# Two-layer decoder trunk: convolution, attention, gated linear attention, gMLP, feed-forward

A Trainium2 kernel in raw Bass, and a series of changes to it. Each change is traced through the code, then its result is given.

The kernel runs `DEPTH` = 2 layers inside a hardware loop on every engine, with the activations resident in SBUF. The sync engine streams weight blocks into a `raw` ring of `RING` = 4 slots; the scalar engine writes a high part `w_hi`, the vector or Pool engine a low part `w_lo`, and the tensor engine sums three products per unit of a block in PSUM. Convolution, windowed attention, gated linear attention and gMLP mixing are written as generators that are interleaved with this stream. Their results feed the branch, output and feed-forward projections, which are drained alternately from banks 0 and 1. All order across engines comes from explicit counting semaphores, most of whose targets grow with the layer index.

## The inputs

The reference program's inputs, by name, type and shape:

~~~text
x_prompt: float32 [1, 256, 1024]
x_sample: float32 [8, 4, 1024]
state_gla: float32 [2, 8, 4, 64, 128]
state_conv: float32 [2, 8, 30, 512]
cache_swa_k: float32 [2, 8, 128, 2, 64]
cache_swa_v: float32 [2, 8, 128, 2, 64]
norm1_g: float32 [2, 1024]
w_in: float32 [2, 1024, 4368]
b_in: float32 [2, 4368]
w_alpha2: float32 [2, 16, 256]
b_alpha: float32 [2, 256]
gla_norm_g: float32 [2, 128]
gmlp_ln_g: float32 [2, 512]
gmlp_ln_b: float32 [2, 512]
w_spatial: float32 [2, 4, 128, 128]
b_spatial: float32 [2, 4, 128]
conv_w: float32 [2, 31, 512]
conv_b: float32 [2, 512]
conv_ln_g: float32 [2, 512]
conv_ln_b: float32 [2, 512]
q_norm_g: float32 [2, 64]
k_norm_g: float32 [2, 64]
sinks: float32 [2, 8]
w_gate: float32 [2, 1024, 4096]
b_gate: float32 [2, 4096]
w_branch: float32 [2, 4, 512, 1024]
w_out: float32 [2, 1024, 1024]
norm2_g: float32 [2, 1024]
w_gate_up: float32 [2, 1024, 5632]
w_down: float32 [2, 2816, 1024]
~~~

## The kernel

This version passes the check below. Parts that the changes do not touch are left out, as marked.

~~~python
import math
from contextlib import ExitStack
import concourse.bass as bass
import numpy as np
from concourse import mybir
DEPTH, D_MODEL, SEQ, DEC_B, DEC_T, PAST = 2, 1024, 256, 8, 4, 2048
WIN, HD, CONV_K, CONV_W = 128, 64, 31, 512
FFN = 2816
IN_COLS = 4368
P = 128
TS = DEC_B * DEC_T
T = SEQ + TS
KC = D_MODEL // P
HC = FFN // P
NSEG = SEQ // 64
HIST = CONV_K - 1
EXT = DEC_T + HIST
NEG = -1.0e30
C_A, C_G, D_Q, D_K, D_V, A_Q, A_K, A_V, A_R, B_U, B_V = 0, 4, 8, 12, 13, 14, 16, 18, 22, 26, 30
NZ = 34
HALVED = (D_K, D_V)
RING = 4
UNIT = P
SLOT = KC * UNIT
DOWN_UNITS = (6, 8, 8)
# ... lines 26 to 31 left out
BLOCKS = DN0 + 3 * KC
TZ, TG = 0, NZ
TB = TG + 4 * KC
TO = TB + 4 * KC
TU = TO + KC
TD = TU + 2 * HC
TILES = TD + KC
PER_BANK = TILES // 2
POOL_BLOCKS = BR0
DVE_BLOCKS = BLOCKS - POOL_BLOCKS
# ... lines 42 to 48 left out
PARAMS = _cols
# ... lines 50 to 55 left out
CONSTS = _cols
STEP = dict(
# ... lines 58 to 62 left out
CONV_AHEAD, CONV_BETWEEN = 10, 2
DVE_LINKS = 161
ACT_LINKS = 3
STORES_PER_LAYER = 9
def z_blocks():
    for t in range(NZ):
        if t in HALVED:
            yield t, 0, 4
            yield t, 4, 4
        else:
            yield t, 0, 8
def trunk_program(nc, dram):
    f32, f32r = mybir.dt.float32, mybir.dt.float32r
    ACT, ALU, AX = mybir.ActivationFunctionType, mybir.AluOpType, mybir.AxisListType
    ctx = ExitStack()
    with ctx:
        def sb(name, cols, dt=f32):
            return ctx.enter_context(nc.sbuf_tensor(name, [P, *cols], dt))
        def sem(name):
            return ctx.enter_context(nc.semaphore(name))
# ... lines 83 to 112 left out
        ps = ctx.enter_context(nc.psum_tensor("ps", [P, 8, 512], f32))
        def p(name, i=0, n=1):
            at = PARAM_AT[name] + i
            return prm[:, at:at + n]
        def c(name, n=None, i=0):
            at = CONST_AT[name] + i
            return cst[:, at:at + (n or P)]
# ... lines 120 to 148 left out
        def taps_of(k):
            a = hist_s[:, k, :, 0:DEC_T]
            return bass.AP(tensor=a.tensor, offset=a.offset, ap=[*a.ap, [1, CONV_K]])
# ... lines 152 to 171 left out
        def E(name):
            if name not in ev:
                ev[name] = sem(name)
            return ev[name]
        def reached(place):
            def at(step):
                while place[0] < STEP[step]:
                    yield
            return at
        block = ctx.enter_context(nc.Block())
        def block_done_at(l, b):
            return l * BLOCKS + (b + 1 + RING)
        def slot_free_at(l, b):
            return l * BLOCKS + (b + 1)
        def wait_lo(eng, l, b, dyn=0, pool=None):
            if (b < POOL_BLOCKS) if pool is None else pool:
                eng.wait_ge(lo_pool, l * POOL_BLOCKS + (b + 1) + dyn)
            else:
                eng.wait_ge(lo_dve, l * DVE_BLOCKS + (b - POOL_BLOCKS + 1 + RING) + dyn)
        def drained_at(l, t):
            return l * PER_BANK + (t // 2 + 2)
        def x_part_at(l, k):
            return l * (5 * KC) + (k + 1)
        @block.sync
        def _(sp):
            sp.dma_start(x[:, :, :], dram["x"].rearrange("p (c t) -> p c t", t=T)).then_inc(x_in, 16)
            sp.dma_start(cst[:, :], dram["consts"]).then_inc(const_in, 16)
            def row(name, i):
                return dram[name][bass.ds(sp.snap(i), 1)].rearrange("a p n -> (a p) n")
            def load(src, n_wait, b, l, dyn, units, layer_free=None):
                s = b % RING
                if b < RING:
                    sp.wait_ge(lo_dve, l * DVE_BLOCKS + (b + 1))
                else:
                    wait_lo(sp, l, b - RING, dyn, n_wait)
                if layer_free is not None:
                    sp.wait_ge(E("layer_free"), layer_free)
                sp.dma_start(raw[:, s, 0:units * UNIT], src).then_inc(raw_in[s], 16)
            with sp.Fori(0, DEPTH) as l:
                l1 = sp.snap(l + 1)
                sp.dma_start(prm[:, :], row("params", l)).then_inc(prm_in, 16)
                sp.dma_start(w_lr[:, :, :], row("w_lr", l).rearrange("p (c n) -> p c n", n=16)).then_inc(prm_in, 16)
                for b in range(RING):
                    load(row("w_z", l * NZ + b), True, b, l, 0, 8)
                sp.dma_start(w_a2[0:16, :], row("w_a2", l)).then_inc(prm_in, 16)
                sp.dma_start(w_sp[:, :, :], row("w_sp", l).rearrange("p (g t) -> p g t", g=4)).then_inc(prm_in, 16)
                sp.dma_start(b_sp[:, :, :], row("b_sp", l).rearrange("p (g t) -> p g t", g=4)).then_inc(prm_in, 16)
                sp.dma_start(hist_s[:, :, :, 0:HIST],
                             row("conv_hist", l).rearrange("p (c b t) -> p c b t", c=4, b=DEC_B))\
                    .then_inc(hist_in, 16)
                sp.dma_start(k_hist, row("k_hist", l)).then_inc(kv_in, 16)
                sp.dma_start(kv[:, 1024:2048], row("v_hist", l)).then_inc(kv_in, 16)
                for old, new in (("cache_k", "k_sample"), ("cache_v", "v_sample")):
                    sp.dma_start(dram[new][bass.ds(l, 1)].rearrange("a b t n -> (a b) t n")[:, 0:WIN - DEC_T, :],
                                 dram[old][bass.ds(l, 1)].rearrange("a b t n -> (a b) t n")[:, DEC_T:WIN, :])\
                        .then_inc(cached, 16)
                for b, (t, u, n) in enumerate(z_blocks()):
                    if b >= RING:
# ... lines 230 to 240 left out
                sp.wait_ge(E("gv_done"), l1)
                sp.dma_start(row("gmlp_v", l).rearrange("p (c t) -> p c t", c=4), z[:, B_V:B_V + 4, SEQ:T]).then_inc(stored, 16)
                sp.wait_ge(E("state_done"), l1)
                sp.dma_start(row("gla_prompt", l), state[:, :, :].rearrange("p a v -> p (a v)")).then_inc(stored, 16)
                sp.wait_ge(E("state_s_done"), l1)
                sp.dma_start(row("gla_sample", l), kv[:, :]).then_inc(stored, 16)
                sp.wait_ge(E("conv_h"), l1)
                sp.dma_start(row("conv_prompt", l).rearrange("p (c t) -> p c t", c=4), hist_p[:, :, SEQ:SEQ + HIST]).then_inc(stored, 16)
                sp.dma_start(row("conv_sample", l), hist_s[:, :, :, :].rearrange("p c b t -> p (c b t)")).then_inc(stored, 16)
                sp.wait_ge(E("qk_done"), l1)
                sp.dma_start(row("k_prompt", l), z[:, D_K, WIN:SEQ]).then_inc(stored, 16)
                sp.dma_start(row("v_prompt", l), z[:, D_V, WIN:SEQ]).then_inc(stored, 16)
                sp.wait_ge(E("tok_copied"), l1)
                for i, new in enumerate(("v_sample", "k_sample")):
                    sp.dma_start(dram[new][bass.ds(l, 1)].rearrange("a b t n -> (a b) t n")[:, WIN - DEC_T:WIN, :],
                                 vs[0:TS, i, :]).then_inc(stored, 16)
                with sp.Fori(0, 2 * HC // RING) as i:
                    for s in range(RING):
                        n = sp.snap(l * 44 + i * RING + s)
                        load(row("w_up", n), False, U0 + s, l, i * RING, 8)
                for d in range(KC):
                    at = 0
                    for q, n in enumerate(DOWN_UNITS):
                        free = d == KC - 1 and q == 2
                        load(row("w_down", l * KC + d)[:, at * UNIT:(at + n) * UNIT], None, DN0 + 3 * d + q, l, 0, n,
                             l1 if free else None)
                        at += n
            sp.wait_ge(bank_free[0], (DEPTH - 1) * PER_BANK + (TILES - 2) // 2 + 2)
            sp.wait_ge(bank_free[1], (DEPTH - 1) * PER_BANK + (TILES - 1) // 2 + 2)
            sp.dma_start(dram["y"].rearrange("p (c t) -> p c t", t=T), x[:, :, :]).then_inc(y_out, 16)
            sp.wait_ge(y_out, 16)
        @block.tensor
        def _(pe):
            place = [0]
            at = reached(place)
            def split_mm(out, slot, u, rh, rl, start, stop):
                wh = w_hi[:, slot, u * UNIT:(u + 1) * UNIT]
                wl = w_lo[:, slot, u * UNIT:(u + 1) * UNIT]
                pe.matmul(out, wh, rh, start=start, stop=False)
                pe.matmul(out, wh, rl, start=False, stop=False)
                return pe.matmul(out, wl, rh, start=False, stop=stop)
            def bank_wait(l, t, dyn=0):
                pe.wait_ge(bank_free[t % 2], l * PER_BANK + (t // 2 + 1) + dyn)
            def sum_chunks(bank, src, n, event, wait_each=None):
                for k in range(n):
                    if wait_each:
                        wait_each(k)
                    mm = pe.matmul(ps[:, bank, 0:T], c("ones"), src[:, k, :], start=k == 0, stop=k == n - 1)
                mm.then_inc(E(event), 1)
            def mixers(l, l1):
# ... lines 291 to 305 left out
                pe.transpose(ps[0:TS, 7, 2 * P:3 * P], z[:, D_V, SEQ:T], c("ident"))
                pe.transpose(ps[0:TS, 7, 3 * P:4 * P], z[:, D_K, SEQ:T], c("ident")).then_inc(E("tok_turned"), 1)
                for kvh in range(2):
                    r = slice(64 * kvh, 64 * kvh + 64)
# ... lines 310 to 333 left out
                pe.wait_ge(E("probs1_copied"), l1)
                for kvh in range(2):
                    r = slice(64 * kvh, 64 * kvh + 64)
                    pe.matmul(ps[r, 2, :], vt[:, 0, r], prob0_t[:, 512 * kvh:512 * kvh + 512], start=True, stop=True)
                    for a in range(2):
                        mm = pe.matmul(ps[r, 3, :], vt[:, a, r], prob1_t[:, a, 512 * kvh:512 * kvh + 512],
                                       start=a == 0, stop=a == 1)
                mm.then_inc(E("prompt_pv"), 1)
                pe.wait_ge(kv_in, l1 * 32)
                pe.wait_ge(E("q_smp"), l1)
                for kvh in range(2):
                    r = slice(64 * kvh, 64 * kvh + 64)
                    for half in range(2):
                        mm = pe.matmul(ps[:, 4 + 2 * kvh + half, :], q_smp[r, :], k_hist[r, half * 512:half * 512 + 512],
                                       start=True, stop=True)
                mm.then_inc(E("smp_hist"), 1)
                yield from at("smp_new")
                pe.wait_ge(E("prompt_od"), l1)
                for kvh in range(2):
# ... lines 353 to 379 left out
                for k in range(2):
                    mm = pe.matmul(ps[:, 4 + k, 0:T], w_a2[0:16, k * P:(k + 1) * P], lr[0:16, :], start=True, stop=True)
                mm.then_inc(E("decay_in"), 1)
                pe.wait_ge(E("smp_od"), l1)
                for h in range(4):
# ... lines 385 to 390 left out
                pe.wait_ge(E("v_copied"), l1)
                pe.wait_ge(E("k_last_done"), l1)
                for a in range(2):
                    for k in range(2):
                        pe.transpose(ps[:, 6, (2 * a + k) * P:(2 * a + k + 1) * P], z[:, A_K + k, a * P:(a + 1) * P],
                                     c("ident"))
                for k in range(2):
                    mm = pe.transpose(ps[0:TS, 7, k * P:(k + 1) * P], z[:, A_K + k, SEQ:T], c("ident"))
                mm.then_inc(E("k_turned"), 1)
                for par in range(2):
                    r = slice(64 * par, 64 * par + 64)
                    for hp in range(2):
                        for ch in range(NSEG):
                            o = slice(64 * (ch % 2), 64 * (ch % 2) + 64)
                            col = (hp * 2 + ch // 2) * 64
                            tok = slice(ch * 64, ch * 64 + 64)
                            pe.matmul(ps[o, 4 + par, col:col + 64], k_neg[r, hp, tok], qz[r, 2 * hp + par, tok],
                                      start=True, stop=True)
                        mm = pe.matmul(ps[0:TS, 4 + par, 256 + hp * TS:256 + hp * TS + TS], k_neg[r, hp, SEQ:T],
                                       qz[r, 2 * hp + par, SEQ:T], start=True, stop=True)
                mm.then_inc(E("att_in"), 1)
                yield from at("chunks")
                pe.wait_ge(E("att_done"), l1)
                pe.wait_ge(E("k_copied"), l1)
                for ch in range(NSEG):
                    a, rows = ch // 2, slice(64 * (ch % 2), 64 * (ch % 2) + 64)
                    for k in range(2):
                        mm = pe.matmul(ps[:, 4 + ch % 2, k * 256:k * 256 + 256], k_tok[rows, a, k * P:(k + 1) * P],
                                       v_tok[rows, a, k * 256:k * 256 + 256], start=True, stop=True)
                    mm.then_inc(E("update"), 1)
                    if ch >= 1:
# ... lines 422 to 433 left out
                              start=True, stop=False, skip_group_check=True)
                    for b in range(DEC_B):
                        cols = slice(h * TS + DEC_T * b, h * TS + DEC_T * b + DEC_T)
                        mm = pe.matmul(ps[:, 6, cols], s_smp[:, b, h // 2, :],
                                       qz[:, h, SEQ + DEC_T * b:SEQ + DEC_T * b + DEC_T], start=False,
                                       stop=b == DEC_B - 1, skip_group_check=True)
                mm.then_inc(E("smp_out"), 1)
                yield from at("smp_update")
                pe.wait_ge(E("k_own_done"), l1)
                pe.wait_ge(E("state_done"), l1)
                for b in range(DEC_B):
                    if b >= 2:
                        pe.wait_ge(E("smp_added"), l * DEC_B + b - 1)
                    for k in range(2):
                        mm = pe.matmul(ps[:, 4 + b % 2, k * 256:k * 256 + 256], k_own[0:TS, b, k * P:(k + 1) * P],
                                       v_tok_s[0:TS, k * 256:k * 256 + 256], start=True, stop=True)
                    mm.then_inc(E("smp_update"), 1)
                yield from at("gla_sums")
                pe.wait_ge(E("gla_sq"), l1)
# ... lines 453 to 573 left out
        def _(act):
            place = [0]
            at = reached(place)
            chain = [0]
            def link(ins, l):
                ins.then_inc(act_link, 1)
                chain[0] += 1
                act.wait_ge(act_link, l * ACT_LINKS + chain[0])
            def split(l, b, dyn=0, dyn_slot=0):
                s = b % RING
                act.wait_ge(raw_in[s], l * (16 * (BLOCKS // RING)) + 16 * (b // RING + 1) + dyn_slot)
                act.wait_ge(blocks_done, slot_free_at(l, b) + dyn)
                act.activation(w_hi[:, s, :], raw[:, s, :], ACT.Copy).then_inc(hi_done, 1)
            def drain(l, b, t, out, bias):
                act.wait_ge(blocks_done, block_done_at(l, b))
                act.activation(out, ps[:, t % 2, 0:T], ACT.Identity, bias=bias).then_inc(bank_free[t % 2], 1)
            def mixers(l, l1):
                yield from at("c_gate")
# ... lines 592 to 596 left out
                act.wait_ge(E("conv_samples"), l1)
                act.activation(sq5, z[:, D_Q:D_Q + 5, :], ACT.Square).then_inc(E("qk_sq"), 1)
                yield from at("qk_rstd")
                act.wait_ge(E("qk_inv"), l1)
                act.activation(r5, r5, ACT.Sqrt).then_inc(E("qk_rstd"), 1)
                yield from at("tok_copied")
                act.wait_ge(E("tok_turned"), l1)
                act.activation(vt[:, :, :].rearrange("p a n -> p (a n)"), ps[:, 7, 0:2 * P], ACT.Copy)
                act.activation(vs[0:TS, :, :].rearrange("p a n -> p (a n)"), ps[0:TS, 7, 2 * P:4 * P], ACT.Copy)\
                    .then_inc(E("tok_copied"), 1)
                act.activation(q_smp[:, :].rearrange("p (j t) -> p j t", j=4), z[:, D_Q:D_Q + 4, SEQ:T], ACT.Copy)\
                    .then_inc(E("q_smp"), 1)
                yield from at("exp0")
                for blk, src, sums in ((0, prob0, "exp0"), (1, prob1, "exp1")):
                    act.wait_ge(E(f"shift{blk}"), l1)
                    for h in range(8):
                        ins = act.activation(src[:, h, :], src[:, h, :], ACT.Exp, bias=small[:, 1, 8 * blk + h:8 * blk + h + 1],
                                             accum_out=small[:, 3, 8 * blk + h:8 * blk + h + 1])
                    ins = act.activation(small[:, 2, 8 * blk:8 * blk + 8], small[:, 2, 8 * blk:8 * blk + 8], ACT.Exp)
                    ins.then_inc(E(sums), 1)
                yield from at("probs_copied")
                act.wait_ge(E("probs0_turned"), l1)
                act.activation(prob0_t, ps[:, 2:4, :], ACT.Copy)
                act.wait_ge(E("probs1_turned"), l1)
                act.activation(prob_t[:, 1024:3072], ps[:, 4:8, :], ACT.Copy).then_inc(E("probs1_copied"), 1)
                yield from at("prompt_od")
                act.wait_ge(E("prompt_pv"), l1)
# ... lines 624 to 641 left out
                    .then_inc(E("probs_s_copied"), 1)
                yield from at("smp_od")
                act.wait_ge(E("smp_pv"), l1)
                act.activation(z[:, D_Q:D_Q + 4, SEQ:T], ps[:, 3, 0:P].rearrange("p (j q) -> p j q", j=4), ACT.Copy)\
                    .then_inc(E("smp_od"), 1)
                act.dma_start(kv[:, :], dram["state"][bass.ds(l, 1)].rearrange("a p n -> (a p) n")).then_inc(state_in, 16)
                yield from at("decay_log")
                act.wait_ge(E("decay_in"), l1)
                for k in range(2):
                    ins = act.activation(e_last[:, k, :], ps[:, 4 + k, 0:T], ACT.Identity, bias=p("b_alpha", k))
                ins.then_inc(E("decay_y"), 1)
                act.wait_ge(E("decay_y"), l1)
                link(act.activation(e_pos, e_last, ACT.Abs), l)
                link(act.activation(e_pos, e_pos, ACT.Exp, scale=-1.0), l)
                act.activation(e_pos, e_pos, ACT.Ln, bias=1.0).then_inc(E("decay_log"), 1)
                act.wait_ge(E("v_turned"), l1)
                act.activation(v_tok, ps[:, 6:8, :], ACT.Copy)
                act.activation(v_tok_s[0:TS, :], ps[0:TS, 2, :], ACT.Copy).then_inc(E("v_copied"), 1)
                yield from at("decay_exp")
                act.wait_ge(E("decay_sum"), l1)
                act.activation(e_pos, bcum, ACT.Exp, scale=1.0 / 16).then_inc(E("e_pos_done"), 1)
                act.activation(k_neg, bcum, ACT.Exp, scale=-1.0 / 16).then_inc(E("e_neg_done"), 1)
                act.wait_ge(E("last_diff"), l1)
                act.activation(e_last, e_last, ACT.Exp, scale=1.0 / 16).then_inc(E("e_last_done"), 1)
                yield from at("k_copied")
                act.wait_ge(E("k_turned"), l1)
                act.activation(k_tok, ps[:, 6, :].rearrange("p (a n) -> p a n", a=2), ACT.Copy)
                act.activation(k_tok_s[0:TS, :], ps[0:TS, 7, 0:2 * P], ACT.Copy).then_inc(E("k_copied"), 1)
                yield from at("gla_o")
                for a in range(2):
# ... lines 672 to 694 left out
                act.activation(gv_tok, ps[:, 2:4, :], ACT.Copy)
                act.activation(gv_tok_s[0:TS, :], ps[0:TS, 6, :], ACT.Copy).then_inc(E("gv_copied"), 1)
                yield from at("cv_sq")
                act.wait_ge(E("cv_centred"), l1)
# ... lines 699 to 707 left out
                ins.then_inc(E("c_out"), 1)
            def input_part(l, k, src):
                act.activation(x_hi[:, k_slot(k), :], src, ACT.Copy).then_inc(xh_done, 1)
            def norm(l, l1, which, count):
                for k in range(KC):
                    act.activation(xn[:, k, :], x[:, k, :], ACT.Square).then_inc(E(f"n{which}_sq"), 1)
                act.wait_ge(E(f"n{which}_inv"), l1)
                act.activation(rs[:, :], rs[:, :], ACT.Sqrt).then_inc(E(f"n{which}_rstd"), 1)
                for k in range(KC):
                    act.wait_ge(xn_done, l * (2 * KC) + (which - 1) * KC + k + 1)
                    input_part(l, count + k, xn[:, k, :])
            act.wait_ge(x_in, 16)
            with act.Fori(0, DEPTH) as l:
# ... lines 721 to 746 left out
                for _ in mix:
                    pass
                act.wait_ge(blocks_done, block_done_at(l, BR0 - 1))
                act.wait_ge(bank_free[0], drained_at(l, TB - 2))
                act.wait_ge(bank_free[1], drained_at(l, TB - 1))
                branch_in = ((A_R, "a_out"), (B_U, "b_out"), (C_A, "c_out"), (D_Q, "smp_od"))
                for i in range(4):
                    tile, event = branch_in[i]
                    act.wait_ge(E(event), l1)
                    for k in range(4):
                        if i >= 2 and k == 0:
                            act.wait_ge(blocks_done, block_done_at(l, BR0 + 4 * (i - 2) + 3))
                        input_part(l, KC + 4 * i + k, z[:, tile + k, :])
                    if i == 0:
# ... lines 761 to 768 left out
                for k in range(KC):
                    if k == 4:
                        act.wait_ge(blocks_done, block_done_at(l, BR0 + 15))
                    act.wait_ge(summed, l * (3 * KC) + (2 * KC + k + 1))
                    input_part(l, 3 * KC + k, gate[:, k, :])
                for t in range(KC):
                    split(l, O0 + t + 3)
                for k in range(2):
                    act.wait_ge(bank_free[k], drained_at(l, TO + KC - 2 + k))
                act.wait_ge(stored, l1 * (16 * STORES_PER_LAYER))
                norm(l, l1, 2, 4 * KC)
                with act.Fori(0, 2 * HC // RING) as i:
                    n = act.snap(i * RING)
                    for s in range(RING):
                        bb = U0 + s + 3
                        split(l, bb, n, i * 16)
                        if s % 2 == 0:
                            act.wait_ge(hid_free, l * HC + (s // 2 + 1) + i * 2)
                            act.wait_ge(blocks_done, block_done_at(l, U0 + s) + n)
                            act.activation(gate_s[:, s // 2, :], ps[:, 0, 0:T], ACT.Silu).then_inc(bank_free[0], 1)
# ... lines 789 to 794 left out
                assert chain[0] == ACT_LINKS, chain[0]
        def branch_blocks(dve, split, l, i):
            for b in range(4):
                split(l, BR0 + 4 * i + b + 3)
                dve.wait_ge(blocks_done, block_done_at(l, BR0 + 4 * i + b))
                if b == 0:
                    dve.wait_ge(E("gates_done"), l * 4 + i + 1)
                for d in range(2):
                    t = 8 * i + 2 * b + d
                    dve.tensor_tensor(gate[:, t, :], ps[:, t % 2, 0:T], gate[:, t, :], ALU.mult).then_inc(bank_free[t % 2], 1)
        @block.vector
        def _(dve):
            chain = [0]
            def link(ins, l):
                ins.then_inc(dve_link, 1)
                chain[0] += 1
                dve.wait_ge(dve_link, l * DVE_LINKS + chain[0])
            def split(l, b, dyn=0):
                if b >= POOL_BLOCKS:
                    s = b % RING
                    dve.wait_ge(hi_done, l * BLOCKS + (b + 1) + dyn)
                    dve.tensor_tensor(w_lo[:, s, :], raw[:, s, :], w_hi[:, s, :].bitcast(f32), ALU.subtract)\
                        .then_inc(lo_dve, 1)
            def input_part(l, k, src):
                dve.wait_ge(xh_done, x_part_at(l, k))
                dve.tensor_tensor(x_lo[:, k_slot(k), :], src, x_hi[:, k_slot(k), :].bitcast(f32), ALU.subtract)\
                    .then_inc(xl_done, 1)
            def inverse(l, l1, sums, n, out, event, eps):
                link(dve.tensor_scalar(out, sums, 1.0 / n, eps, ALU.mult, ALU.add), l)
                dve.reciprocal(out, out).then_inc(E(event), 1)
            def norm(l, l1, which, count):
                dve.wait_ge(E(f"n{which}_sums"), l1)
                inverse(l, l1, ps[:, 7, 0:T], D_MODEL, rs[:, :], f"n{which}_inv", 1e-6)
                dve.wait_ge(E(f"n{which}_rstd"), l1)
                for k in range(KC):
                    dve.scalar_tensor_tensor(out=xn[:, k, :], in0=x[:, k, :], scalar=p(f"norm{which}", k), in1=rs[:, :],
                                             op0=ALU.mult, op1=ALU.mult).then_inc(xn_done, 1)
                for k in range(KC):
                    input_part(l, count + k, xn[:, k, :])
            def bcast(ap, n):
                return ap.unsqueeze(1).to_broadcast([P, n, ap.shape[1]])
# ... lines 836 to 876 left out
            def layer_norm(l, l1, tile, mean_bank, var_bank, name):
                t4 = z[:, tile:tile + 4, :]
                dve.wait_ge(E(f"{name}_mean"), l1)
                dve.scalar_tensor_tensor(out=t4, in0=bcast(ps[:, mean_bank, 0:T], 4), scalar=-1.0 / 512, in1=t4,
                                         op0=ALU.mult, op1=ALU.add).then_inc(E(f"{name}_centred"), 1)
                yield
                dve.wait_ge(E(f"{name}_var"), l1)
                inverse(l, l1, ps[:, var_bank, 0:T], 512, rs[:, :], f"{name}_inv", 1e-5)
                yield
                dve.wait_ge(E(f"{name}_rstd"), l1)
                dve.tensor_tensor(t4, t4, bcast(rs[:, :], 4), ALU.mult).then_inc(E(f"{name}_scaled"), 1)
            def softmax_in(l, l1, cols, event):
                link(dve.tensor_tensor(small[:, 0, cols], small[:, 0, cols], p("sink", 0, 18)[:, cols], ALU.max), l)
                dve.tensor_scalar(small[:, 1, cols], small[:, 0, cols], -1.0, None, ALU.mult)
                dve.tensor_tensor(small[:, 2, cols], p("sink", 0, 18)[:, cols], small[:, 0, cols], ALU.subtract)\
                    .then_inc(E(event), 1)
            def softmax_out(l, l1, cols, probs, event):
                link(dve.tensor_tensor(small[:, 3, cols], small[:, 3, cols], small[:, 2, cols], ALU.add), l)
                link(dve.reciprocal(small[:, 4, cols], small[:, 3, cols]), l)
                n, m = probs.shape[1], probs.shape[2]
                dve.tensor_tensor(probs, probs, small[:, 4, cols].unsqueeze(2).to_broadcast([P, n, m]), ALU.mult)\
                    .then_inc(E(event), 1)
            def mixers(l, l1):
# ... lines 900 to 911 left out
                link(dve.tensor_tensor(z[:, D_Q:D_Q + 5, :], z[:, D_Q:D_Q + 5, :], bcast(c("cos", T), 5), ALU.mult), l)
                dve.tensor_tensor(z[:, D_Q:D_Q + 5, :], z[:, D_Q:D_Q + 5, :], r5, ALU.add).then_inc(E("qk_done"), 1)
                yield
                dve.wait_ge(E("scores0"), l1)
# ... lines 916 to 947 left out
                link(dve.scalar_tensor_tensor(out=prob_s[:, :, 1024:1056], in0=ps[:, 2:4, 0:TS], scalar=HD ** -0.5,
                                              in1=bcast(c("new", TS), 2), op0=ALU.mult, op1=ALU.add), l)
                link(dve.tensor_reduce(small[:, 0, 16:18], prob_s, AX.X, ALU.max), l)
                softmax_in(l, l1, slice(16, 18), "shift_s")
                yield
                dve.wait_ge(E("exp_s"), l1)
                softmax_out(l, l1, slice(16, 18), prob_s, "probs_s")
                yield
                yield
                dve.wait_ge(E("decay_y"), l1)
                link(dve.tensor_scalar(bcum, e_last, 0.0, None, ALU.min), l)
                dve.wait_ge(E("decay_log"), l1)
                link(dve.tensor_tensor(bcum, bcum, e_pos, ALU.subtract), l)
                for k in range(2):
                    ins = dve.tensor_tensor_scan(e_last[:, k, :], c("seg", T), bcum[:, k, :], 0.0, ALU.mult, ALU.add)
                link(ins, l)
                dve.tensor_copy(bcum, e_last).then_inc(E("decay_sum"), 1)
                dve.wait_ge(E("decay_sum"), l1)
                for k in range(2):
                    v, w = e_last[:, k, 0:SEQ].rearrange("p (n i) -> p n i", i=64), bcum[:, k, 0:SEQ].rearrange("p (n i) -> p n i", i=64)
# ... lines 968 to 977 left out
                dve.wait_ge(E("e_neg_done"), l1)
                dve.tensor_tensor(k_neg, z[:, A_K:A_K + 2, :], k_neg, ALU.mult).then_inc(E("k_neg_done"), 1)
                dve.wait_ge(E("e_last_done"), l1)
                dve.wait_ge(E("k_neg_done"), l1)
                dve.tensor_tensor(z[:, A_K:A_K + 2, :], z[:, A_K:A_K + 2, :], e_last, ALU.mult).then_inc(E("k_last_done"), 1)
                yield
                dve.wait_ge(E("att_in"), l1)
# ... lines 985 to 999 left out
                for ch in range(NSEG):
# ... lines 1001 to 1003 left out
                    for k in range(2):
                        for par in range(2):
# ... lines 1006 to 1009 left out
                            else:
                                ins = dve.scalar_tensor_tensor(out=state[r, k, :], in0=state[r, k, :],
                                                               scalar=e_pos[r, k, ch * 64 + 63:ch * 64 + 64], in1=u,
                                                               op0=ALU.mult, op1=ALU.add)
                    ins.then_inc(E("state_done") if ch == NSEG - 1 else E("state_step"), 1)
                    if ch < NSEG - 1:
                        dve.wait_ge(E("state_step"), l * NSEG + ch + 1)
# ... lines 1017 to 1065 left out
                yield
            dve.nop().then_inc(lo_dve, RING)
            dve.nop().then_inc(blocks_done, RING)
            dve.nop().then_inc(bank_free[0], 1)
            dve.nop().then_inc(bank_free[1], 1)
            dve.nop().then_inc(hid_free, 2)
            dve.memset(qz[:, :, :], 0.0)
            dve.memset(attz[:, :, :, :], 0.0)
# ... lines 1074 to 1077 left out
            with dve.Fori(0, DEPTH) as l:
# ... lines 1079 to 1082 left out
                dve.wait_ge(E("lr_sums"), l1)
                dve.tensor_scalar(lr[0:16, :], ps[0:16, 6, 0:T], p("b_lr")[0:16], None, ALU.add).then_inc(E("lr_ready"), 1)
                conv_steps, mix = conv(l, l1), mixers(l, l1)
                for _ in range(CONV_AHEAD):
                    next(conv_steps, None)
                for _ in mix:
                    for _ in range(CONV_BETWEEN):
                        next(conv_steps, None)
                for _ in conv_steps:
                    pass
                for _ in layer_norm(l, l1, C_A, 2, 3, "cv"):
                    pass
                for b in range(BR0, BR0 + 3):
                    split(l, b)
                branch_in = ((A_R, "a_out"), (B_U, "b_out"), (C_A, "c_out"), (D_Q, "smp_od"))
                for i in range(4):
                    tile, event = branch_in[i]
                    dve.wait_ge(E(event), l1)
                    for k in range(4):
                        input_part(l, KC + 4 * i + k, z[:, tile + k, :])
                    if i >= 1:
                        branch_blocks(dve, split, l, i - 1)
                branch_blocks(dve, split, l, 3)
                for k in range(KC):
                    input_part(l, 3 * KC + k, gate[:, k, :])
                for t in range(KC):
                    split(l, O0 + t + 3)
                    dve.wait_ge(blocks_done, block_done_at(l, O0 + t))
                    dve.tensor_tensor(x[:, t, :], ps[:, t % 2, 0:T], x[:, t, :], ALU.add).then_inc(bank_free[t % 2], 1)
                dve.wait_ge(stored, l1 * (16 * STORES_PER_LAYER))
                dve.wait_ge(cached, l1 * 32)
                norm(l, l1, 2, 4 * KC)
                dve.wait_ge(xn_done, l * (2 * KC) + 2 * KC)
                dve.nop().then_inc(E("layer_free"), 1)
                with dve.Fori(0, 2 * HC // RING) as i:
                    n = dve.snap(i * RING)
                    for s in range(RING):
                        split(l, U0 + s + 3, n)
                        if s % 2:
                            k = s // 2
                            dve.wait_ge(bank_free[0], l * PER_BANK + ((TU + s - 1) // 2 + 2) + i * 2)
                            dve.wait_ge(blocks_done, block_done_at(l, U0 + s) + n)
                            dve.tensor_tensor(hidden[:, k, :], ps[:, 1, 0:T], gate_s[:, k, :], ALU.mult).then_inc(bank_free[1], 1)
                            dve.wait_ge(hid_hi, l * HC + (k + 1) + i * 2)
                            o = bass.ds(i * 2 + k, 1)
                            dve.tensor_tensor(h_lo[:, o, :], hidden[:, k:k + 1, :], h_hi[:, o, :].bitcast(f32), ALU.subtract)\
                                .then_inc(hid_lo, 1)
                            dve.nop().then_inc(hid_free, 1)
                for t in range(KC):
                    for q in range(3):
                        b = DN0 + 3 * t + q + 3
                        if b < BLOCKS:
                            split(l, b)
                    dve.wait_ge(blocks_done, block_done_at(l, DN0 + 3 * t + 2))
                    dve.tensor_tensor(x[:, t, :], ps[:, t % 2, 0:T], x[:, t, :], ALU.add).then_inc(bank_free[t % 2], 1)
                assert chain[0] == DVE_LINKS, chain[0]
        @block.gpsimd
        def _(pool):
            pool.wait_ge(const_in, 16)
            with pool.Fori(0, DEPTH) as l:
# ... lines 1143 to 1150 left out
                for i in range(1, 4):
                    for d in range(KC):
                        t = i * KC + d
                        pool.wait_ge(bank_free[t % 2], drained_at(l, TB + t))
                        if i >= 2:
                            pool.wait_ge(summed, l * (3 * KC) + (i - 2) * KC + d + 1)
                        pool.tensor_tensor(gate[:, d, :], gate[:, d, :], gate[:, t, :], ALU.add).then_inc(summed, 1)
def k_slot(k):
    if KC <= k < 3 * KC:
        i, u = (k - KC) // 4, (k - KC) % 4
        return 4 * (i % 2) + u
    return k % KC
def constants():
    t = np.zeros((P, CONSTS), np.float32)
    def put(name, a):
        t[0:a.shape[0], CONST_AT[name]:CONST_AT[name] + a.shape[1]] = a
# ... lines 1167 to 1202 left out
def kernel(**inputs):
# ... lines 1204 to 1206 left out
    L = DEPTH
    def per_feature(v):
        return v.reshape(L, -1, P).transpose(0, 2, 1)
    def blocks(w):
        k, n = w.shape[1] // P, w.shape[2] // P
        return np.ascontiguousarray(w.reshape(L, k, P, n, P).transpose(0, 3, 2, 1, 4)).reshape(L * n, P, k * P)
# ... lines 1213 to 1264 left out
    for name, v in arrays.items():
        dram[name] = nc.dram_tensor(f"in_{name}", v.shape, mybir.dt.from_np(v.dtype), kind="ExternalInput").ap()
    for name, shape in outs.items():
        dram[name] = nc.dram_tensor(f"out_{name}", shape, mybir.dt.float32, kind="ExternalOutput").ap()
# ... lines 1269 to 1283 left out
~~~

## The check

Each version is built for the chip and then run in the instruction-level simulator with its race detector on. The run must end, and the outputs must be finite and agree with the reference within bounds. A version can fail by a data race (a PSUM bank conflict among them), a semaphore race, a deadlock, NaN or inf, wrong values, a read of memory that it has not written, or a refusal by the build. The simulator fills memory that was never written with NaN and refuses most reads of bytes that still belong to an earlier tile.

## Change 1, to the kernel above

~~~diff
--- before.py
+++ after.py
@@ -261,9 +261,11 @@
                 for d in range(KC):
                     at = 0
                     for q, n in enumerate(DOWN_UNITS):
-                        free = d == KC - 1 and q == 2
-                        load(row("w_down", l * KC + d)[:, at * UNIT:(at + n) * UNIT], None, DN0 + 3 * d + q, l, 0, n,
-                             l1 if free else None)
+                        if d == KC - 1 and q == 2:
+                            sp.wait_ge(stored, l1 * (16 * STORES_PER_LAYER))
+                            sp.wait_ge(xn_done, l * (2 * KC) + 2 * KC)
+                            sp.wait_ge(cached, l1 * 32)
+                        load(row("w_down", l * KC + d)[:, at * UNIT:(at + n) * UNIT], None, DN0 + 3 * d + q, l, 0, n)
                         at += n
             sp.wait_ge(bank_free[0], (DEPTH - 1) * PER_BANK + (TILES - 2) // 2 + 2)
             sp.wait_ge(bank_free[1], (DEPTH - 1) * PER_BANK + (TILES - 1) // 2 + 2)
@@ -1110,10 +1112,7 @@
                     dve.wait_ge(blocks_done, block_done_at(l, O0 + t))
                     dve.tensor_tensor(x[:, t, :], ps[:, t % 2, 0:T], x[:, t, :], ALU.add).then_inc(bank_free[t % 2], 1)
                 dve.wait_ge(stored, l1 * (16 * STORES_PER_LAYER))
-                dve.wait_ge(cached, l1 * 32)
                 norm(l, l1, 2, 4 * KC)
-                dve.wait_ge(xn_done, l * (2 * KC) + 2 * KC)
-                dve.nop().then_inc(E("layer_free"), 1)
                 with dve.Fori(0, 2 * HC // RING) as i:
                     n = dve.snap(i * RING)
                     for s in range(RING):
~~~

The change drops the `layer_free` signal and the `cached` wait from the vector engine, and has the sync engine wait on `stored`, `xn_done` and `cached` itself before the last `w_down` load. Two things are to be checked: whether those three counts imply that every reader of `prm` and the other per-layer buffers is finished, and whether each count is reachable when the sync engine waits there.

`layer_free` was raised by a `dve.nop()` behind waits for the same three semaphores, which grow per layer by 144 (`stored`, nine stores of 16), 32 (`cached`) and 16 (`xn_done`). The last eight `xn_done` increments sit on the `scalar_tensor_tensor` that reads `p(f"norm{which}", k)` for norm 2. It follows `E(f"n{which}_sums")` from the tensor engine and `E(f"n{which}_rstd")` from the scalar engine. The Trainium skill (PSUM — Partial Sum Buffer) calls the VectorE and ScalarE queues strict FIFO and has matmuls complete in program order, so these engines' mixer reads of `prm`, `w_a2` and `k_hist` lie behind that count. `stored` covers `kv` and `hist_s`. The sync engine's waits carry what the nop carried.

At `d == KC - 1 and q == 2` all nine stores and both cache copies are already issued and finish on their own. The preceding load, block `DN0 + 22`, waited on `lo_dve` for block `DN0 + 18`, which the vector engine splits only after norm 2. All three counts are reached.

Verdict: it passes the check.

Result: the version passed the check.

## Change 2, on top of change 1

This one passes the check and is taken as given; a later change starts from it.

~~~diff
--- before.py
+++ after.py
@@ -198,14 +198,12 @@
             sp.dma_start(cst[:, :], dram["consts"]).then_inc(const_in, 16)
             def row(name, i):
                 return dram[name][bass.ds(sp.snap(i), 1)].rearrange("a p n -> (a p) n")
-            def load(src, n_wait, b, l, dyn, units, layer_free=None):
+            def load(src, n_wait, b, l, dyn, units):
                 s = b % RING
                 if b < RING:
                     sp.wait_ge(lo_dve, l * DVE_BLOCKS + (b + 1))
                 else:
                     wait_lo(sp, l, b - RING, dyn, n_wait)
-                if layer_free is not None:
-                    sp.wait_ge(E("layer_free"), layer_free)
                 sp.dma_start(raw[:, s, 0:units * UNIT], src).then_inc(raw_in[s], 16)
             with sp.Fori(0, DEPTH) as l:
                 l1 = sp.snap(l + 1)
~~~

## Change 3, on top of change 2

~~~diff
--- before.py
+++ after.py
@@ -198,12 +198,14 @@
             sp.dma_start(cst[:, :], dram["consts"]).then_inc(const_in, 16)
             def row(name, i):
                 return dram[name][bass.ds(sp.snap(i), 1)].rearrange("a p n -> (a p) n")
-            def load(src, n_wait, b, l, dyn, units):
+            def load(src, n_wait, b, l, dyn, units, also=()):
                 s = b % RING
                 if b < RING:
                     sp.wait_ge(lo_dve, l * DVE_BLOCKS + (b + 1))
                 else:
                     wait_lo(sp, l, b - RING, dyn, n_wait)
+                for sem_, value in also:
+                    sp.wait_ge(sem_, value)
                 sp.dma_start(raw[:, s, 0:units * UNIT], src).then_inc(raw_in[s], 16)
             with sp.Fori(0, DEPTH) as l:
                 l1 = sp.snap(l + 1)
@@ -259,11 +261,10 @@
                 for d in range(KC):
                     at = 0
                     for q, n in enumerate(DOWN_UNITS):
-                        if d == KC - 1 and q == 2:
-                            sp.wait_ge(stored, l1 * (16 * STORES_PER_LAYER))
-                            sp.wait_ge(xn_done, l * (2 * KC) + 2 * KC)
-                            sp.wait_ge(cached, l1 * 32)
-                        load(row("w_down", l * KC + d)[:, at * UNIT:(at + n) * UNIT], None, DN0 + 3 * d + q, l, 0, n)
+                        free = () if d < KC - 1 or q < 2 else (
+                            (stored, sp.snap(l1 * (16 * STORES_PER_LAYER))), (xn_done, sp.snap(l * (2 * KC) + 2 * KC)),
+                            (cached, sp.snap(l1 * 32)))
+                        load(row("w_down", l * KC + d)[:, at * UNIT:(at + n) * UNIT], None, DN0 + 3 * d + q, l, 0, n, free)
                         at += n
             sp.wait_ge(bank_free[0], (DEPTH - 1) * PER_BANK + (TILES - 2) // 2 + 2)
             sp.wait_ge(bank_free[1], (DEPTH - 1) * PER_BANK + (TILES - 1) // 2 + 2)
@@ -409,6 +410,14 @@
                         mm = pe.matmul(ps[0:TS, 4 + par, 256 + hp * TS:256 + hp * TS + TS], k_neg[r, hp, SEQ:T],
                                        qz[r, 2 * hp + par, SEQ:T], start=True, stop=True)
                 mm.then_inc(E("att_in"), 1)
+                pe.wait_ge(E("k_last_done"), l1)
+                for a in range(2):
+                    for k in range(2):
+                        pe.transpose(ps[:, 6, (2 * a + k) * P:(2 * a + k + 1) * P], z[:, A_K + k, a * P:(a + 1) * P],
+                                     c("ident"))
+                for k in range(2):
+                    mm = pe.transpose(ps[0:TS, 7, k * P:(k + 1) * P], z[:, A_K + k, SEQ:T], c("ident"))
+                mm.then_inc(E("k_turned"), 1)
                 yield from at("chunks")
                 pe.wait_ge(E("att_done"), l1)
                 pe.wait_ge(E("k_copied"), l1)
@@ -440,7 +449,6 @@
                 mm.then_inc(E("smp_out"), 1)
                 yield from at("smp_update")
                 pe.wait_ge(E("k_own_done"), l1)
-                pe.wait_ge(E("state_done"), l1)
                 for b in range(DEC_B):
                     if b >= 2:
                         pe.wait_ge(E("smp_added"), l * DEC_B + b - 1)
~~~

The change passes the three end-of-layer waits through `also` in `load`, adds a block of `A_K` transposes signalling `k_turned` after `att_in`, and removes a `state_done` wait. Two things are to be checked: whether `k_turned` counts keep the `k_copied` reads of `ps` banks 6 and 7 apart from all transposes, and whether `smp_update` matmuls follow the state update's reads of banks 4 and 5.

The first block of transposes fills `ps[:, 6, ...]` and `ps[0:TS, 7, ...]` and increments `k_turned`. In layer 0 that makes 1, equal to `l1`, so `act.wait_ge(E("k_turned"), l1)` opens and the scalar engine reads all 512 columns of bank 6 into `k_tok`. The tensor engine meanwhile goes through 20 matmuls into banks 4 and 5 to the added `pe.wait_ge(E("k_last_done"), l1)`. That count was already met before the first block; the vector engine raises it after `e_last_done`, which precedes the copies on the scalar engine. The added transposes then write bank 6 on all 128 partitions, while `pe.wait_ge(E("k_copied"), l1)` stands only after `at("chunks")`. Read and write of bank 6 are unordered, which is a data race. In layer 1 the doubled `k_turned` already stands at 2 before any transpose.

The `ch == NSEG - 1` update raises `state_done`, which the tensor engine no longer awaits at `smp_update` before writing `ps[:, 4 + b % 2, ...]`. Those matmuls come after the added block in its program, so bank 6 is met first.

Verdict: it fails with a data race.

Result: the version failed with a data race.

~~~text
PsumBankConflict: PSUM bank conflict (core 0): PE WRITE(ps) and the earlier Activation READ(ps) both use PSUM bank 6, partitions 0-31, and nothing orders them: the earlier instruction is Activation instruction #155 and engine PE is only synchronized with Activation instructions through #152. Two engines may not access one 2048-byte PSUM bank within the same 32-partition quadrant at the same time, reads included and whether or not their bytes overlap (here partitions 0-127 on Activation and 0-127 on PE): the bank is one single-ported RAM per partition and the hardware does not arbitrate. On trn2 the NEFF runs to completion and NRT reports TRAINIUM_NC_ERROR_TYPE_PSUM_COLLISION (NRT_EXEC_COMPLETED_WITH_ERR, code 1004), a colliding read can return corrupted data and a colliding Activation or DVE write is mostly dropped; measured for every pairing of a PE write, an Activation read or write and a DVE read or write in one block, clean across quadrants and across banks. Order the two with a semaphore wait, or put them on different banks. (neuron-cc's scheduler fences such pairs, in a pass concourse does not run; Tile serializes the accesses to each PSUM bank.)
[cut]
~~~

## Change 4, to the kernel above

~~~diff
--- before.py
+++ after.py
@@ -775,8 +775,8 @@
                     split(l, O0 + t + 3)
                 for k in range(2):
                     act.wait_ge(bank_free[k], drained_at(l, TO + KC - 2 + k))
+                norm(l, l1, 2, 4 * KC)
                 act.wait_ge(stored, l1 * (16 * STORES_PER_LAYER))
-                norm(l, l1, 2, 4 * KC)
                 with act.Fori(0, 2 * HC // RING) as i:
                     n = act.snap(i * RING)
                     for s in range(RING):
@@ -954,8 +954,10 @@
                 softmax_out(l, l1, slice(16, 18), prob_s, "probs_s")
                 yield
                 yield
-                dve.wait_ge(E("decay_y"), l1)
-                link(dve.tensor_scalar(bcum, e_last, 0.0, None, ALU.min), l)
+                dve.wait_ge(E("decay_in"), l1)
+                for k in range(2):
+                    ins = dve.tensor_scalar(bcum[:, k, :], ps[:, 4 + k, 0:T], p("b_alpha", k), 0.0, ALU.add, ALU.min)
+                link(ins, l)
                 dve.wait_ge(E("decay_log"), l1)
                 link(dve.tensor_tensor(bcum, bcum, e_pos, ALU.subtract), l)
                 for k in range(2):
~~~

The change moves the scalar engine's `stored` wait behind its second `norm`, and has the vector engine compute `bcum` from `ps` after `decay_in` instead of from `e_last` after `decay_y`. Two things are to be checked: whether the memory that `norm` writes through `xn` and `rs` is disjoint from every pending store's source, and whether the new reads of `ps` banks 4 and 5 are ordered against conflicting accesses.

In `norm` the scalar engine's eight Square results now go into `xn` ahead of its `stored` wait. Its Sqrt on `rs` needs `E(f"n{which}_inv")`, which the vector engine raises only after its own kept wait on `stored`. So only the Square writes lose their order behind the stores. They stand after all of `mixers` in the scalar engine's program, and the second place lies inside `mixers`, so it is met first.

One increment, `mm.then_inc(E("decay_in"), 1)`, follows the `w_a2` matmuls into banks 4 and 5. It releases the scalar engine's reads of `ps[:, 4 + k, 0:T]` into `e_last`. It now also releases the vector engine's reads of the same 288 columns on the same 128 partitions into `bcum`. The vector engine's next wait on the scalar engine, `decay_log`, comes after its reads, and no wait holds the scalar reads back for them. Both engines can be in bank 4 together. The Trainium skill (PSUM — Partial Sum Buffer) counts two engines on one bank and quadrant as a collision, reads against reads included, so this is a data race.

Verdict: it fails with a data race.

Result: the version failed with a data race.

~~~text
PsumBankConflict: PSUM bank conflict (core 0): Activation READ(ps) and the earlier DVE READ(ps) both use PSUM bank 4, partitions 0-31, and nothing orders them: the earlier instruction is DVE instruction #134 and engine Activation is only synchronized with DVE instructions through #125. Two engines may not access one 2048-byte PSUM bank within the same 32-partition quadrant at the same time, reads included and whether or not their bytes overlap (here partitions 0-127 on DVE and 0-127 on Activation): the bank is one single-ported RAM per partition and the hardware does not arbitrate. On trn2 the NEFF runs to completion and NRT reports TRAINIUM_NC_ERROR_TYPE_PSUM_COLLISION (NRT_EXEC_COMPLETED_WITH_ERR, code 1004), a colliding read can return corrupted data and a colliding Activation or DVE write is mostly dropped; measured for every pairing of a PE write, an Activation read or write and a DVE read or write in one block, clean across quadrants and across banks. Order the two with a semaphore wait, or put them on different banks. (neuron-cc's scheduler fences such pairs, in a pass concourse does not run; Tile serializes the accesses to each PSUM bank.)
[cut]
~~~
